# A change to a kernel

A Trainium2 kernel in raw Bass. Each change is traced through the code before it is run; then its result is given, and at the end why.

## The inputs

From the reference program:

~~~python
D_MODEL = 1024
BATCH = 1
SEQ = 256
DEPTH = 4
N_MIXERS = 3
N_FOX_LAYERS = (DEPTH + 2) // 3
N_HGRN_LAYERS = (DEPTH + 1) // 3
N_CONV_LAYERS = DEPTH // 3
FOX_HEADS = 16
FOX_HEAD_DIM = D_MODEL // FOX_HEADS
FOX_BLOCK = 128
FOX_IN_WIDTH = 3 * D_MODEL + FOX_HEADS
FORGET_BIAS_INIT = 1.0
HGRN_EXPAND = 128
HGRN_HEADS = D_MODEL // HGRN_EXPAND
HGRN_KEY_DIM = HGRN_EXPAND
HGRN_VAL_DIM = D_MODEL // HGRN_HEADS
HGRN_KEY_WIDTH = HGRN_HEADS * HGRN_KEY_DIM
HGRN_VAL_WIDTH = HGRN_HEADS * HGRN_VAL_DIM
HGRN_IN_WIDTH = 2 * HGRN_KEY_WIDTH + 2 * HGRN_VAL_WIDTH
HGRN_CHUNK = 64
CONV_WIDTH = 3
N_GROUPS = 4
EXPERTS_PER_GROUP = 8
N_EXPERTS = N_GROUPS * EXPERTS_PER_GROUP
TOP_K = 2
EXPERT_DIM = 256
DEEPNORM_ALPHA = (2 * DEPTH) ** 0.25
DEEPNORM_BETA = (8 * DEPTH) ** -0.25
LN_EPS = 1e-5
RMS_EPS = 1e-6
kernel_name = 'hybrid_fox_hgrn2_shortconv_hmoe_deepnorm'
_drawn_inputs = setup_inputs
def setup_inputs(seed: int = 0) -> dict:
    key = jax.random.key(seed)
    ks = jax.random.split(key, 22)
    d = D_MODEL
    return {
        'x': _normal(ks[0], (BATCH, SEQ, d), 1.0),
        'ln_mix_g': 1.0 + _normal(ks[1], (DEPTH, d), 0.02),
        'ln_mix_b': _normal(ks[2], (DEPTH, d), 0.02),
        'ln_ffn_g': 1.0 + _normal(ks[3], (DEPTH, d), 0.02),
        'ln_ffn_b': _normal(ks[4], (DEPTH, d), 0.02),
        'fox_w_in': _normal(ks[5], (N_FOX_LAYERS, d, FOX_IN_WIDTH), d ** -0.5),
        'fox_b_f': FORGET_BIAS_INIT + _normal(ks[6], (N_FOX_LAYERS, FOX_HEADS), 0.1),
        'fox_w_out': _normal(ks[7], (N_FOX_LAYERS, d, d), d ** -0.5 * DEEPNORM_BETA),
        'hgrn_w_in': _normal(ks[8], (N_HGRN_LAYERS, d, HGRN_IN_WIDTH), d ** -0.5),
        'hgrn_lb_logits': _normal(ks[9], (DEPTH, HGRN_KEY_WIDTH), 0.1),
        'hgrn_norm_g': 1.0 + _normal(ks[10], (N_HGRN_LAYERS, HGRN_VAL_DIM), 0.02),
        'hgrn_w_out': _normal(ks[11], (N_HGRN_LAYERS, HGRN_VAL_WIDTH, d), HGRN_VAL_WIDTH ** -0.5 * DEEPNORM_BETA),
        'conv_w_in': _normal(ks[12], (N_CONV_LAYERS, d, 3 * d), d ** -0.5),
        'conv_w': _normal(ks[13], (N_CONV_LAYERS, CONV_WIDTH, d), CONV_WIDTH ** -0.5),
        'conv_w_out': _normal(ks[14], (N_CONV_LAYERS, d, d), d ** -0.5 * DEEPNORM_BETA),
        'moe_w_group': _normal(ks[15], (DEPTH, d, N_GROUPS), d ** -0.5),
        'moe_b_group': _normal(ks[16], (DEPTH, N_GROUPS), 0.01),
        'moe_w_expert': _normal(ks[17], (DEPTH, d, N_EXPERTS), d ** -0.5),
        'moe_b_expert': _normal(ks[18], (DEPTH, N_EXPERTS), 0.01),
        'moe_w_gate': _normal(ks[19], (DEPTH, N_EXPERTS, d, EXPERT_DIM), d ** -0.5),
        'moe_w_up': _normal(ks[20], (DEPTH, N_EXPERTS, d, EXPERT_DIM), d ** -0.5),
        'moe_w_down': _normal(ks[21], (DEPTH, N_EXPERTS, EXPERT_DIM, d), EXPERT_DIM ** -0.5 * DEEPNORM_BETA),
    }
def setup_inputs(seed=0):
    import zlib
    import numpy as np
    out = dict(_drawn_inputs(seed))
    spreads = {}
    factors = {'fox_b_f': 3.877,
     'hgrn_lb_logits': 6.402,
     'hgrn_norm_g': 7.12,
     'moe_b_group': 8.0,
     'moe_b_expert': 8.0}
    for name, (base, spread) in spreads.items():
        noise = np.random.default_rng([zlib.crc32(name.encode()), seed]).standard_normal(out[name].shape)
        drawn = base * np.exp(spread * noise) if base else spread * noise
        out[name] = __import__('jax').numpy.asarray(drawn.astype(out[name].dtype))
    for name, factor in factors.items():
        out[name] = (out[name] * factor).astype(out[name].dtype)
    return out
~~~

## The kernel

This version passes the check below. Parts that the changes do not touch are left out, as marked.

~~~python
import math
from contextlib import ExitStack
import numpy as np
import concourse.bass as bass
from concourse import mybir
F32 = mybir.dt.float32
I32 = mybir.dt.int32
ACT = mybir.ActivationFunctionType
ALU = mybir.AluOpType
AX = mybir.AxisListType.X
P = 128
D = 1024
KD = D // P
T = 256
TC = T // P
DEPTH = 4
HEADS, HD = 16, 64
HH, HK = 8, 128
CW = 3
NG, EG = 4, 8
NE = NG * EG
ED = 256
FC = ED // P
HB = 512
NH = D // HB
LN_EPS, RMS_EPS = 1e-5, 1e-6
ALPHA = float((2 * DEPTH) ** 0.25)
BIG = 1e30
QE = 4
W = P // QE
NQ = NE // QE
NW = T // W
GU = 4
QU = GU + FC
# ... lines 35 to 41 stand in the diff
FREE = 1
KINDS = [layer % 3 for layer in range(DEPTH)]
IN_UNITS = {0: 6, 1: 8, 2: 6}
WEIGHTS_FIRST = {0: range(4), 1: (2, 3), 2: range(6)}
HGRN_ORDER = [2, 3, 0, 1, 4, 5, 6, 7]
MIX_UNITS = {k: n + NH for k, n in IN_UNITS.items()}
MIX_AT = [sum(MIX_UNITS[KINDS[i]] + NQ * QU for i in range(l)) for l in range(DEPTH)]
MOE_AT = [MIX_AT[l] + MIX_UNITS[KINDS[l]] for l in range(DEPTH)]
PACKED = MOE_AT[-1] + NQ * QU
# ... lines 51 to 57 stand in the diff
    for l in range(DEPTH):
        for m in range(MIX_UNITS[KINDS[l]]):
            put(("mix", l, m), order[m % RING])
# ... lines 61 to 67 stand in the diff
    return at, nth
SLOT_OF, NTH = slot_plan()
LEVELS = [64, 32, 16, 8, 4, 2, 1]
DIRECT = 3
# ... lines 72 to 74 left out
def constants():
# ... lines 76 to 92 left out
    parts["ident"] = np.eye(P)
    at, n = {}, 0
    for name, a in parts.items():
        at[name] = (n, n + a.shape[1])
        n += a.shape[1]
# ... lines 98 to 104 stand in the diff
SOON = 6
class Fills:
    def __init__(self):
        self.no, self.bank, self.drains = {}, {}, {}
        self.of = {"A": 0, "V": 0}
        self.user, self.before = {}, {}
# ... lines 111 to 116 left out
        self.before[key] = self.user.get(bank)
        self.user[bank] = key
    def mark(self, name, banks):
        self.before[name] = [self.user[b] for b in banks if b in self.user]
# ... lines 121 to 212 left out
FILLS = plan()
def build(nc, a, out):
    with ExitStack() as ctx:
        def sb(name, shape, dt=F32):
            return ctx.enter_context(nc.sbuf_tensor(name, shape, dt))
        def sem(name):
# ... lines 219 to 237 stand in the diff
        def region(t, at, shape):
            n = int(np.prod(shape))
            v = t[:, at:at + n]
            if len(shape) == 1:
                return v
# ... lines 243 to 248 stand in the diff
        o_sb = region(work, O_AT, [TC, D])
        cum = region(work, O_AT, [2, T])
# ... lines 251 to 258 stand in the diff
        nmax = region(extra, 1952, [3, TC])
        rsum = region(extra, 1958, [2, TC])
        oT = region(work, 0, [KD, T])
        affine = region(work, EARLY_AT, [2, D])
        qT = region(work, 0, [HH, T])
        kT = region(work, 2048, [HH, T])
        fg = region(work, 4096, [TC, D])
        i_sb = region(work, 6144, [TC, D])
# ... lines 267 to 269 left out
        tables = region(work, TABLES_AT, [TABLES.shape[1]])
# ... lines 271 to 275 left out
        fT = region(extra, 5120, [HH, T])
        norm_g = region(small, 384, [HK])
        ssq = region(small, 336, [TC, HH])
        ssq_t = region(small, 352, [TC, HH])
        rms = region(small, 368, [TC, HH])
        bT = region(work, 0, [KD, T])
# ... lines 282 to 294 stand in the diff
        lnv = region(small, 30, [TC])
        rstd = region(small, 32, [TC])
        nt = region(small, 34, [TC])
        nmr = region(small, 36, [TC])
        lg = region(small, 40, [TC, NG + NE])
        gm = region(small, 112, [TC])
        eq = region(small, 114, [TC, EG])
        vm4 = region(small, 130, [TC, NG])
# ... lines 303 to 307 left out
        ege = region(small, 218, [TC, NG + 1])
        gsum = region(small, 228, [TC])
        den = region(small, 230, [TC])
        w1 = region(small, 232, [TC])
        w2 = region(small, 234, [TC])
        cmax = region(small, 236, [1])
        lb_in_sb = region(small, 240, [DEPTH, KD])
        lb_e = region(small, 272, [DEPTH, KD])
# ... lines 316 to 332 stand in the diff
        bank_filled = sem("bank_filled")
        drained_by = {"A": sem("drained_act"), "V": sem("drained_dve")}
        x_ready, z_ready = [sem(f"x_ready{c}") for c in range(TC)], sem("z_ready")
# ... lines 336 to 341 stand in the diff
        fg_ready, log_ready = sem("fg_ready"), sem("log_ready")
        lbx_ready, lbe_ready, diag_ready = sem("lbx_ready"), sem("lbe_ready"), sem("diag_ready")
        sg_ready, qd_ready, kd_ready, ssq_ready, on_ready = (
            sem(n) for n in ("sg_ready", "qd_ready", "kd_ready", "ssq_ready", "on_ready"))
        ssqe_ready, rms_seed = sem("ssqe_ready"), sem("rms_seed")
        on_soon, pool_step = sem("on_soon"), sem("pool_step")
        odd_ready, level_picked = sem("odd_ready"), sem("level_picked")
        pad_set, y_conv = sem("pad_set"), sem("y_conv")
        dge_ready, ege_ready, picked_ready, most_ready = (sem(n) for n in ("dge_ready", "ege_ready", "picked_ready", "most_ready"))
        rank_ready = sem("rank_ready")
        MOE = ("sel_ready", "gathered", "xw_ready", "silu_ready", "h_ready", "hT_filled", "hT_ready",
               "y0_ready", "y1_ready", "sel_made")
        first = {n: sem(f"{n}_1") for n in MOE}
        more = {n: sem(f"{n}_n") for n in MOE + ("combined", "shifted")}
        first["unit_used"], more["unit_used"] = unit_used, sem("unit_used_n")
        more_in = [sem(f"more_in{s}") for s in range(RING)]
        out_written = sem("out_written")
        def spare(sems):
            return FREE if sems is more else 0
        def filled(key):
            return bank_filled, FILLS.no[key]
# ... lines 363 to 366 left out
            return 3 * (j // 2) + (c + 1 if j % 2 == 0 else TC + 1)
        def bank(key, n=HB, at=0):
            return psum[:, FILLS.bank[key], at:at + n]
        def landed(*unit):
# ... lines 371 to 376 stand in the diff
        def mix_used(l, m):
            kind = KINDS[l]
            if m >= IN_UNITS[kind]:
                return (half_ready, 2 * l + 1) if m == IN_UNITS[kind] else (z_ready, TC * (2 * l + 1))
            name = {0: "qqkkvv", 1: "ffqqiigg", 2: "bbcchh"}[kind][m]
            if name in "vig" or (kind == 1 and name == "f"):
                return filled((("fg" if name == "f" else name), l, m % 2, TC - 1))
            return filled((name, l, 2 * (m % 2) + 1))
# ... lines 385 to 392 left out
        def _(sp):
            def load(at, *unit):
                if unit == ("mix", 0, 0):
                    for s in range(PARTS):
                        cols = slice(s * UNIT // PARTS, (s + 1) * UNIT // PARTS)
                        sp.dma_start(slot(*unit)[:, cols], a["units"][at][:, cols]).then_inc(
                            part_in[s - 1] if s else unit_in[SLOT_OF[unit]], 16)
                elif unit[0] == "moe" and unit[2] == NQ * QU - 1:
                    for j in range(FC):
                        cols = slice(j * UNIT // FC, (j + 1) * UNIT // FC)
                        sp.dma_start(slot(*unit)[:, cols], a["units"][at][:, cols]).then_inc(
                            half_in if j else unit_in[SLOT_OF[unit]], 16)
                else:
                    sp.dma_start(slot(*unit), a["units"][at]).then_inc(unit_in[SLOT_OF[unit]], 16)
            def mixer(l):
                for m in range(MIX_UNITS[KINDS[l]]):
                    if m >= RING:
                        sp.wait_ge(*mix_used(l, m - RING))
                    elif l:
# ... lines 412 to 423 stand in the diff
                elif KINDS[l] == 0 and s in (RING, RING + 2):
                    sp.wait_ge(*(filled if s == RING else drained)(("O", l, HEADS - 1)))
                elif KINDS[l] == 2 and s == RING:
                    sp.wait_ge(z_ready, TC * (2 * l + 1))
                elif l:
                    sp.wait_ge(*moe_used(l - 1, NQ * QU - 1))
# ... lines 430 to 439 stand in the diff
                sp.wait_ge(unit_used, NQ * QU * (l + 1))
                with sp.Fori(0, NW - 1) as w:
                    with sp.Fori(0, NQ) as q:
# ... lines 443 to 450 stand in the diff
            for l in range(DEPTH):
                mixer(l)
                experts(l)
                runs = more_path(sp, l, runs, experts_more)
                sp.wait_ge(more["unit_used"], runs * (MORE * QU) + FREE)
            for c in range(TC):
                sp.wait_ge(last_ready, 2 * (c + 1))
                sp.dma_start(out[0, c * P:(c + 1) * P, :], x[:, c, :]).then_inc(out_written, 16)
            sp.wait_ge(out_written, 16 * TC)
        @block.gpsimd
        def _(pool):
            def small_loads():
                pool.dma_start(lb_in_sb, a["hgrn_lb_logits"].rearrange("r (p k) -> p r k", k=KD)).then_inc(lb_in, 16)
                pool.dma_start(b_router[:, :, 0:NG], a["moe_b_group"].partition_broadcast(P)).then_inc(b_in, 16)
                pool.dma_start(b_router[:, :, NG:], a["moe_b_expert"].partition_broadcast(P)).then_inc(b_in, 16)
# ... lines 466 to 469 left out
            def load_last_affine():
                l = DEPTH - 1
                pool.wait_ge(*moe_used(l, [v for v in range(NQ * QU) if SLOT_OF["moe", l, v] == RING][-1]))
                for g, name in enumerate(("ln_ffn_g", "ln_ffn_b")):
                    pool.dma_start(affine[:, g, :], a[name][l].partition_broadcast(P)).then_inc(last_in, 16)
# ... lines 475 to 479 left out
            def norm_soon(l):
# ... lines 481 to 490 left out
                for c in range(TC):
                    o = o_sb[:, c, 0:SOON * HK].rearrange("p (h v) -> p h v", v=HK)
                    nc.gpsimd.tensor_tensor(o, o, rms[:, c, 0:SOON].unsqueeze(2).to_broadcast([P, SOON, HK]), ALU.mult).then_inc(on_soon, 1)
            pool.dma_start(affine_t[:].rearrange("p j g k -> p (j g k)"), a["affine"]).then_inc(affine_in, 16)
            for l in range(DEPTH):
                kind, j = KINDS[l], KINDS[:l].count(KINDS[l])
                if kind == 0:
                    if l:
                        pool.wait_ge(x_ready[1], 4 * l - 2)
                    pool.dma_start(wf, a["fox_w_f"][j].rearrange("(k p) c -> p k c", p=P)).then_inc(wf_in, 16)
                    pool.dma_start(bf, a["fox_b_f"][j].partition_broadcast(P)).then_inc(wf_in, 16)
                if l == 0:
# ... lines 503 to 509 stand in the diff
                    pool.wait_ge(x_ready[1], 4 * l)
                if kind == 0:
                    nc.gpsimd.memset(qa[64:66, :, :], 1.0).then_inc(ones_set, 1)
# ... lines 513 to 516 left out
                    pool.dma_start(qa[65:66, :, :], cum[0:HEADS, 0:1, :]).then_inc(cum_in, 16)
                    pool.dma_start(ka[64:65, :, :], cum[0:HEADS, 1:2, :]).then_inc(cum_in, 16)
                elif kind == 1:
                    pool.wait_ge(log_ready, 4)
                    for h in range(HH):
# ... lines 522 to 524 left out
                        if h >= 2:
                            pool.wait_ge(*filled(("sc", l, h - 2, TC - 1)))
# ... lines 527 to 540 left out
        def _(pe):
            for s in (first["hT_filled"], more["hT_filled"], more["unit_used"], more["combined"]):
                pe.sem_inc(s, FREE)
            pe.wait_ge(const_in, 16)
            def free(key):
                before = FILLS.before[key]
                for b in before if isinstance(before, list) else [before] if before else []:
                    for part in range(len(FILLS.drains[b])):
# ... lines 549 to 555 stand in the diff
                    last = nc.tensor.transpose(bank(key, P, i * P), t, ident)
                last.then_inc(bank_filled, 1)
            def x_transposes(j, c, half):
                if j < 0:
# ... lines 560 to 562 left out
                transposes(("xT", j, c, half), [x[:, c, (4 * half + i) * P:(4 * half + i + 1) * P] for i in range(4)])
            def wait_xT(j, c, k):
                half, i = divmod(k, KD // 2)
                if i % 2 == 0 and (j >= 0 or i == 0):
                    pe.wait_ge(*drained(("xT", j, c, half), i // 2))
            def weights_unit(l, n, name, m0):
                pe.wait_ge(*landed("mix", l, n))
                w = slot("mix", l, n).rearrange("p (s k c) -> p s k c", s=HB // P, k=KD)
                for m in range(2):
                    key = (name, l, m0 + m)
                    free(key)
                    for s in range(2):
                        if (l, n) == (0, 0) and 2 * m + s:
                            pe.wait_ge(part_in[2 * m + s - 1], 16)
                        for k in range(KD):
# ... lines 578 to 580 left out
                            last = nc.tensor.matmul(bank(key, T, s * T), w[:, 2 * m + s, k, :], xT[:, k, :],
                                                    start=(k == 0), stop=(k == KD - 1))
                    last.then_inc(bank_filled, 1)
            def tokens_unit(l, n, name, h, chunks=range(TC)):
                pe.wait_ge(*landed("mix", l, n))
                w = slot("mix", l, n).rearrange("p (k c) -> p k c", k=KD)
                for c in chunks:
                    key = (name, l, h, c)
                    free(key)
                    for k in range(KD):
                        if n == 0:
                            wait_xT(2 * l - 1, c, k)
                        last = nc.tensor.matmul(bank(key), xT[:, k, c * P:(c + 1) * P], w[:, k, :],
                                                start=(k == 0), stop=(k == KD - 1))
                    last.then_inc(bank_filled, 1)
# ... lines 596 to 603 stand in the diff
                    pe.wait_ge(*landed("mix", l, n))
                    w = slot("mix", l, n).rearrange("p (k c) -> p k c", k=KD)
                    for part in [range(KD // 2), range(KD // 2, KD)] if between and h == 0 else [range(KD)]:
                        if between and h == 0 and part[0]:
                            between()
                        for c in range(TC):
                            for k in part:
                                if (h, c) == (NH - 1, TC - 1) and k >= KD - 3 and k < KD - 1:
                                    x_transposes(2 * l, 0, k - (KD - 3))
                                last = nc.tensor.matmul(psum[:, 4 + NH * c + h, :], lhs[:, k, c * P:(c + 1) * P], w[:, k, :],
                                                        start=False, stop=(k == KD - 1), skip_group_check=True)
                            if h == NH - 1:
                                last.then_inc(z_ready, 1)
                    if h == 0:
                        last.then_inc(half_ready, 1)
            def o_transposes(l, c, half):
                transposes(("oT", l, c, half), [o_sb[:, c, (4 * half + i) * P:(4 * half + i + 1) * P] for i in range(4)])
            def attention(l, j):
# ... lines 622 to 626 left out
                for c in range(TC):
                    for k in range(KD):
                        last = nc.tensor.matmul(bank(key, HEADS, c * HEADS), xT[:, k, c * P:(c + 1) * P], wf[:, k, :],
                                                start=(k == 0), stop=(k == KD - 1))
                last.then_inc(bank_filled, 1)
                for m in range(2):
                    weights_unit(l, 2 + m, "k", 2 * m)
# ... lines 634 to 642 stand in the diff
                tokens_unit(l, 5, "v", 1, [0])
                def scores(h):
                    key = ("S", l, h)
                    free(key)
                    nc.tensor.matmul(bank(key, P), qa[0:66, h, 0:P], ka[0:66, h, 0:P], start=True, stop=True)
                    nc.tensor.matmul(bank(key, T, P), qa[0:66, h, P:T], ka[0:66, h, :],
# ... lines 649 to 655 left out
                for h in range(2, HEADS + 3):
                    if AHEAD <= h < HEADS:
                        scores(h)
                    if h == HEADS + 1:
                        pe.wait_ge(*drained(("O", l, HEADS // 2 - 1)))
                        for c in range(TC):
                            o_transposes(l, c, 0)
                    if 2 <= h < HEADS + 2:
# ... lines 664 to 666 left out
                        pe.wait_ge(p_ready, j * HEADS + g + 1)
                        for i in range(3):
                            last = nc.tensor.transpose(bank(key, P, i * P), sm[:, g % 3, i * P:(i + 1) * P], ident)
                        last.then_inc(bank_filled, 1)
# ... lines 671 to 684 left out
                pe.wait_ge(*drained(("O", l, HEADS - 1)))
                for c in range(TC):
                    o_transposes(l, c, 1)
                residual([1])
                pe.wait_ge(*drained(("oT", l, 0, 1)))
                pe.wait_ge(*drained(("oT", l, 1, 1)))
                output_projection(l, oT)
            def hgrn(l):
# ... lines 693 to 698 stand in the diff
                                     start=True, stop=True).then_inc(bank_filled, 1)
                for m in range(2):
                    weights_unit(l, 2 + m, "q", 2 * m)
                for c in range(TC):
# ... lines 703 to 712 left out
                pe.wait_ge(spans_in, 16)
                pe.wait_ge(*drained(("i", l, 1, 1)))
                for h in range(HH + 2):
                    if h < HH:
                        lfh = [fg[:, c, h * P:(h + 1) * P] for c in range(TC)]
                        for c in range(TC):
                            key = ("E", l, h, c)
                            free(key)
                            nc.tensor.matmul(bank(key), lfh[c], spans[:, 0:HB], start=True, stop=True).then_inc(bank_filled, 1)
# ... lines 722 to 725 left out
                        nc.tensor.matmul(bank(key, P, 3 * P), lfh[1], tri, start=True, stop=True).then_inc(bank_filled, 1)
                    if 1 <= h <= HH:
# ... lines 728 to 734 left out
                        for c in range(TC):
# ... lines 736 to 742 left out
                            for i, m in enumerate(LEVELS[:DIRECT]):
                                for b in range(P // (2 * m)):
                                    at = 2 * m * b
                                    last = nc.tensor.matmul(psum[at:at + m, FILLS.bank[key], at + m:at + 2 * m],
# ... lines 747 to 749 left out
                            last.then_inc(bank_filled, 1)
                        key = ("dg", l, g)
                        free(key)
                        for c in range(TC):
                            last = nc.tensor.matmul(bank(key, P, c * P), kT[:, g, c * P:(c + 1) * P],
                                                    qT[:, g, c * P:(c + 1) * P], start=True, stop=True)
                        last.then_inc(bank_filled, 1)
# ... lines 757 to 781 left out
                pe.wait_ge(*drained(("oT", l, 1, 0)))
                output_projection(l, oT, last_heads)
            def convolution(l):
                for i, name in enumerate("bch"):
# ... lines 786 to 791 stand in the diff
            def gather(sems, n, par, half, to=1):
                pe.wait_ge(sems["sel_made"], n + 1)
                if to == 1:
                    pe.wait_ge(sems["xw_ready"], n * 2 + (half + FREE))
                for i in range(4):
                    for c in range(TC):
                        xk = x[:, c, (4 * half + i) * P:(4 * half + i + 1) * P]
                        last = nc.tensor.matmul(psum[:, to, i * P:(i + 1) * P], xk, sel[:, par, c, :],
                                                start=(c == 0), stop=(c == TC - 1))
                last.then_inc(sems["gathered"], 1)
            def quad(sems, n, par, slots, ahead, last_quad):
                pe.wait_ge(sems["h_ready"], n + FREE)
                for u in range(GU):
                    if u and last_quad and sems is first:
                        pe.wait_ge(sems["xw_ready"], n * 2 + (2 + FREE))
                        keep_busy(2, 1)
                    if u % (GU // 2) == 0:
                        pe.wait_ge(sems["xw_ready"], n * 2 + (u // (GU // 2) + 1 + FREE))
                    pe.wait_ge(*slots[u][1])
                    w = slots[u][0].rearrange("p (t e k f) -> p e k t f", t=2, e=QE, f=ED)
                    for kk in range(KD // GU):
                        k = u * (KD // GU) + kk
                        for e in range(QE):
                            rows = slice(W * e, W * (e + 1))
                            last = nc.tensor.matmul(psum[rows, 0, :].rearrange("p (t f) -> p t f", t=2),
                                                    xw[:, k, rows], w[:, e, kk],
                                                    start=(k == 0), stop=(k == KD - 1))
                    last.then_inc(sems["unit_used"], 1)
                if ahead:
                    gather(sems, n + 1, 1 - par, 0)
                pe.wait_ge(sems["h_ready"], n + (1 + FREE))
# ... lines 823 to 826 left out
                for c in range(TC):
                    last = nc.tensor.transpose(psum[:, 3, (FC + c) * P:(FC + c + 1) * P], selg[:, par, c, :], ident)
                last.then_inc(sems["hT_filled"], 1)
                if ahead:
                    gather(sems, n + 1, 1 - par, 1)
                pe.wait_ge(sems["hT_ready"], n + 1)
# ... lines 833 to 838 stand in the diff
                            pe.wait_ge(half_in, 16 * (n // NQ + 1))
                        for e in range(QE):
                            rows = slice(W * e, W * (e + 1))
                            last = nc.tensor.matmul(psum[rows, 2 + h, :], hT[:, j, rows], w[:, e, j],
                                                    start=(j == 0), stop=(j == FC - 1))
                    last.then_inc(sems["unit_used"], 1)
                def combine(h):
                    pe.wait_ge(sems[("y0_ready", "y1_ready")[h]], n + (1 + FREE))
                    for c in range(TC):
                        last = nc.tensor.matmul(psum[:, 4 + NH * c + h, :], hT[:, FC + c, :], y_sb[:, h * HB:(h + 1) * HB],
                                                start=False, stop=last_quad, skip_group_check=True)
                        if last_quad and sems is first and h == NH - 1:
                            last.then_inc(z_ready, 1)
                    if last_quad and sems is first and h == 0:
                        last.then_inc(half_ready, 1)
                    return last
                if last_quad:
# ... lines 856 to 858 left out
                    last = combine(1)
                else:
                    for h in range(NH):
                        down(h)
                        last = combine(h)
                if sems is more:
                    last.then_inc(more["combined"], 1)
            def experts(l):
                gather(first, l * NQ, 0, 0)
                gather(first, l * NQ, 0, 1, 2)
                for q in range(NQ):
                    units = [("moe", l, q * QU + u) for u in range(QU)]
# ... lines 871 to 881 left out
            for l in range(DEPTH):
# ... lines 883 to 890 left out
                for c in range(TC):
# ... lines 892 to 894 left out
                    for k in (0, 1, 4, 5, 2, 3, 6, 7):
                        wait_xT(2 * l, c, k)
                        last = nc.tensor.matmul(bank(("logits", l), NG + NE, c * 64), xT[:, k, c * P:(c + 1) * P],
# ... lines 898 to 904 stand in the diff
                pe.wait_ge(picked_ready, l + 1)
                nc.tensor.matmul(bank(key, NE), strict, picked[:, 0, :], start=True, stop=True)
                nc.tensor.matmul(bank(key, 2 * NE, NE), ones, picked[:, 0, :].unsqueeze(1).to_broadcast([P, 2, NE]),
                                 start=True, stop=False)
                nc.tensor.matmul(bank(key, NE, NE), strict, picked[:, 1, :], start=False, stop=False)
                nc.tensor.matmul(bank(key, NE, 2 * NE), ones, picked[:, 1, :], start=False, stop=True).then_inc(bank_filled, 1)
                keep_busy(1, FILLS.bank["logits", l])
# ... lines 912 to 920 left out
        def _(act):
# ... lines 922 to 926 left out
            def drain(key, dst, src, func=ACT.Copy, **kw):
                act.wait_ge(*filled(key))
# ... lines 929 to 931 left out
            def x_drains(j, chunks):
                for c in chunks:
                    for half in range(2):
                        key = ("xT", j, c, half)
                        if j < 0:
                            drain(key, xT[:, 4 * half:4 * half + 4, 0:P], bank(key).rearrange("p (k t) -> p k t", k=4))
                            continue
                        if X_DRAINS(j, c, half) == "AA":
                            act.wait_ge(*filled(key))
# ... lines 941 to 1009 left out
            def hgrn(l):
# ... lines 1011 to 1021 left out
                for c in range(TC):
                    for half in range(2):
                        key = ("kT", l, c, half)
                        act.wait_ge(*filled(key))
                        heads, tokens = slice(4 * half, 4 * half + 4), slice(c * P, (c + 1) * P)
                        gates = bank(key).rearrange("p (k t) -> p k t", k=4)
                        nc.scalar.activation(fT[:, heads, tokens], gates, ACT.Copy)
                        nc.scalar.activation(kT[:, heads, tokens], gates, ACT.Copy, scale=-1.0, bias=1.0).then_inc(drained_by["A"], 1)
                        f = fg[:, c, half * HB:(half + 1) * HB]
                        nc.scalar.activation(f, f, ACT.Ln).then_inc(log_ready, 1)
                for name, to, func in (("i", i_sb, ACT.Copy), ("g", sg_sb, ACT.Silu)):
                    for h in range(NH):
                        for c in range(TC):
                            drain((name, l, h, c), to[:, c, h * HB:(h + 1) * HB], bank((name, l, h, c)), func)
                nc.scalar.preload_act_table_set("natural_log_exp_and_others")
                for h in range(HH + 2):
# ... lines 1038 to 1047 left out
                    if h >= 2:
                        g = h - 2
                        act.wait_ge(*filled(("pv", l, g)))
# ... lines 1051 to 1065 left out
            def tokens(l, sems, n, par, half, at=1):
                act.wait_ge(sems["gathered"], n * 2 + half + 1)
                for i in range(4):
                    ins = scaled(2 * l, 4 * half + i, xw[:, 4 * half + i, :], psum[:, at, i * P:(i + 1) * P])
# ... lines 1070 to 1076 stand in the diff
                act.wait_ge(sems["unit_used"], n * QU + (QU + spare(sems)))
                nc.scalar.activation(y_sb[:, HB:D], psum[:, 3, :], ACT.Copy).then_inc(sems["y1_ready"], 1)
            def experts(l):
                tokens(l, first, l * NQ, 0, 0)
                tokens(l, first, l * NQ, 0, 1, 2)
                with act.Fori(0, NQ // 2 - 1) as i:
# ... lines 1083 to 1093 left out
            act.wait_ge(affine_in, 16)
            for sems in (first, more):
                act.sem_inc(sems["xw_ready"], FREE)
                act.sem_inc(sems["y1_ready"], FREE)
# ... lines 1098 to 1105 stand in the diff
                    attention(l, KINDS[:l].count(0))
                elif KINDS[l] == 1:
                    hgrn(l)
                else:
# ... lines 1110 to 1118 left out
        def _(dve):
# ... lines 1120 to 1127 left out
            def x_drains(j, chunks):
                for c in chunks:
                    for half in range(2):
                        key = ("xT", j, c, half)
                        if j < 0:
                            dve.wait_ge(*filled(key))
# ... lines 1134 to 1136 left out
                        if X_DRAINS(j, c, half) == "VV":
                            dve.wait_ge(*filled(key))
# ... lines 1139 to 1143 left out
            def o_drains(l):
                key = ("oT", l, 1, 1)
                dve.wait_ge(*filled(key))
                v.tensor_copy(oT[:, 4:8, P:T], bank(key).rearrange("p (k t) -> p k t", k=4)).then_inc(drained_by["V"], 1)
# ... lines 1148 to 1378 left out
            def router(l):
# ... lines 1380 to 1383 left out
                v.tensor_tensor(lg, bank(key, P).rearrange("p (c e) -> p c e", c=TC)[:, :, 0:NG + NE],
                                b_router[:, l, :].unsqueeze(1).to_broadcast([P, TC, NG + NE]), ALU.add).then_inc(drained_by["V"], 1)
# ... lines 1386 to 1395 left out
                v.tensor_tensor(picked, a1, a2, ALU.add).then_inc(picked_ready, 1)
                step(v.tensor_tensor(m2, m2, og, ALU.mult))
                v.tensor_reduce(dge[:, :, NG], m2, AX, ALU.add).then_inc(dge_ready, 1)
                key = ("rank", l)
                dve.wait_ge(*filled(key))
                v.scalar_tensor_tensor(out=rank, in0=bank(key, TC * NE).rearrange("p (c e) -> p c e", c=TC), scalar=1.0,
                                       in1=picked, op0=ALU.add, op1=ALU.mult).then_inc(rank_ready, 1)
                v.tensor_reduce(cmax, bank(key, NE, 2 * NE), AX, ALU.max).then_inc(drained_by["V"], 1)
                dve.wait_ge(rank_ready, l + 1)
            def gate_values(l):
                dve.wait_ge(*drained(("rank", l)))
                v.tensor_scalar(most[:, l:l + 1], cmax, float(WINDOW_LIMIT), None, ALU.is_gt).then_inc(most_ready, 1)
# ... lines 1408 to 1415 left out
            def select(sems, n, e0, par, between=None):
                if sems is first:
# ... lines 1418 to 1420 left out
                v.tensor_tensor(s, over(rank[:, :, bass.ds(e0, QE)], W),
                                iota.unsqueeze(1).unsqueeze(1).to_broadcast([P, TC, QE, W]),
                                ALU.is_equal).then_inc(sems["sel_made"], 1)
                if between is not None:
                    gate_values(between)
                dve.wait_ge(sems["sel_made"], n + 1)
                v.tensor_tensor(g, s, over(gates[:, :, bass.ds(e0, QE)], W), ALU.mult).then_inc(sems["sel_ready"], 1)
            def quad(sems, n, ahead):
# ... lines 1429 to 1435 stand in the diff
                v.tensor_copy(y_sb[:, 0:HB], psum[:, 2, :]).then_inc(sems["y0_ready"], 1)
            def experts(l):
                n0 = l * NQ
                select(first, n0, 0, 0, l)
                with dve.Fori(0, NQ // 2 - 1) as i:
                    for par in range(2):
                        quad(first, i * 2 + (n0 + par),
# ... lines 1443 to 1446 left out
            def experts_more(l, runs):
                dve.wait_ge(z_ready, TC * (2 * l + 2))
                with dve.Fori(0, NW - 1) as w:
                    v.tensor_scalar(rank, rank, float(-W), None, ALU.add).then_inc(more["shifted"], 1)
# ... lines 1451 to 1456 left out
            for sems in (first, more):
                dve.sem_inc(sems["h_ready"], FREE)
                dve.sem_inc(sems["y0_ready"], FREE)
            x_drains(-1, [1])
            dve.wait_ge(affine_in, 16)
# ... lines 1462 to 1477 left out
def packed(inputs):
    units = np.empty((PACKED, P, UNIT), np.float32)
    w_in = {0: inputs["fox_w_in"], 1: inputs["hgrn_w_in"], 2: inputs["conv_w_in"]}
    w_out = {0: inputs["fox_w_out"], 1: inputs["hgrn_w_out"], 2: inputs["conv_w_out"]}
    for l in range(DEPTH):
# ... lines 1483 to 1492 left out
        moe = units[MOE_AT[l]:MOE_AT[l] + NQ * QU].reshape(NQ, QU, P, UNIT)
# ... lines 1494 to 1517 left out
~~~

## The check

Each version is built for the chip and then run in the instruction-level simulator with its race detector on. The run must end, and the outputs must be finite and agree with the reference within bounds. A version can fail by a data race, a semaphore race, a deadlock, NaN or inf, wrong values, a read of memory that it has not written, or a refusal by the build. The simulator fills memory that was never written with NaN and refuses most reads of bytes that still belong to an earlier tile. The race detector takes semaphore waits and drains, with what follows from them, as order. Queue order serves between TensorE's matmuls and transposes, except in the row-tile case below; on another engine it does not order a compute instruction's write after an earlier compute instruction's read, whatever the distance. It also counts as data races, when nothing orders them, two engines on one PSUM bank and 32-partition quadrant, reads included; two matmuls from different row tiles of one tiling mode into one bank and quadrant; and two Pool instructions in which different Q7 cores both read or both write the same 16 partitions, the cores being counted from each operand's start partition. A wait on an engine's compute instruction covers its earlier compute instructions. Most reads of SBUF or PSUM bytes last written under another tensor's name are refused, padding included.

## Change 1, to the kernel above

~~~diff
--- before.py
+++ after.py
@@ -35,7 +35,7 @@
 UNIT = 4096
 RING = 6
 EARLY = 5
-SLOTS = RING + EARLY
+SLOTS = RING + EARLY + 1
 PARTS = 4
 WINDOW_LIMIT = W
 MORE = (NW - 1) * NQ
@@ -51,7 +51,7 @@
 def slot_plan():
     at, nth, held = {}, {}, [0] * SLOTS
     order = list(range(RING))
-    e0, e1, e2, e3, e4 = range(RING, SLOTS)
+    e0, e1, e2, e3, e4, last = range(RING, SLOTS)
     def put(unit, slot):
         held[slot] += 1
         at[unit], nth[unit] = slot, held[slot]
@@ -61,7 +61,7 @@
         r = [order[k] for k in range(RING)]
         cycle = {0: r[2:] + [e3, e4, e0, e2, e1] + r[:2],
                  1: r[4:] + r[:2] + [e0, e1, e2, e3, e4] + r[2:4],
-                 2: [e1, e2, e3, e4] + r[2:] + [r[0], e0, r[1]]}[KINDS[l]]
+                 2: [e1, e2, e3, e4] + r[2:] + [r[0], e0, r[1]]}[KINDS[l]] + [last]
         for v in range(NQ * QU):
             put(("moe", l, v), cycle[v % SLOTS])
         order = [s for s in (cycle * 2)[NQ * QU % SLOTS:][:SLOTS] if s < RING]
@@ -98,7 +98,10 @@
     tables = np.concatenate(spans[:SUMMED] + [i > j] + [sum(masks[:DIRECT + 1])] + masks[DIRECT + 1:], 1).astype(np.float32)
     return np.concatenate([np.asarray(a, np.float32) for a in parts.values()], 1), at, tables
 CONST, CONST_AT, TABLES = constants()
-EARLY_AT = 4688
+MIXER_TABLES = CONST_AT["iota"][0]
+SHARED = KD * T + MIXER_TABLES + KD * (NG + NE)
+MOE_SCRATCH = UNIT - SHARED
+EARLY_AT = 4960
 O_AT = 10240
 TABLES_AT = EARLY_AT + (EARLY - 1) * UNIT
 AHEAD = 3
@@ -219,19 +222,19 @@
             return ctx.enter_context(nc.semaphore(name))
         ring = sb("ring", [P, RING, UNIT])
         x = sb("x", [P, TC, D])
-        xT = sb("xT", [P, KD, T])
         affine_t = sb("affine_t", [P, 2 * DEPTH, 2, KD])
-        const = sb("const", [P, CONST.shape[1]])
-        work = sb("work", [P, EARLY_AT + EARLY * UNIT])
+        const = sb("const", [P, CONST.shape[1] - MIXER_TABLES])
+        memory = sb("memory", [P, SHARED + EARLY_AT + EARLY * UNIT])
+        work = memory[:, SHARED:]
         extra = work[:, O_AT + TC * D:]
         small = sb("small", [P, 512])
-        w_router = sb("w_router", [P, KD, NG + NE])
         b_router = sb("b_router", [P, DEPTH, NG + NE])
         taps = sb("taps", [P, CW, KD])
-        most = sb("most", [P, DEPTH], I32)
         psum = ctx.enter_context(nc.psum_tensor("psum", [P, 8, HB], F32))
+        mixer_tables = memory[:, KD * T:KD * T + MIXER_TABLES]
         def table(name):
-            return const[:, CONST_AT[name][0]:CONST_AT[name][1]]
+            first, end = CONST_AT[name]
+            return mixer_tables[:, first:end] if end <= MIXER_TABLES else const[:, first - MIXER_TABLES:end - MIXER_TABLES]
         ident, ones, tri, strict = (table(n) for n in ("ident", "ones", "tri", "strict"))
         ln_eps = table("eps")
         alpha_i, causal, iota, rev = (table(n) for n in ("alpha", "causal", "iota", "rev"))
@@ -243,6 +246,8 @@
             names = "abcd"[:len(shape)]
             spec = f"p ({' '.join(names)}) -> p {' '.join(names)}"
             return v.rearrange(spec, **{k: s for k, s in zip(names[:-1], shape[:-1])})
+        xT = region(memory, 0, [KD, T])
+        w_router = region(memory, KD * T + MIXER_TABLES, [KD, NG + NE])
         qa = region(work, 0, [HEADS, T])
         ka = region(work, 4096, [HEADS, T])
         v_sb = region(work, 8192, [TC, D])
@@ -251,8 +256,8 @@
         lf = region(work, O_AT + 512, [TC, HEADS])
         lf_t = region(work, O_AT + 544, [TC, HEADS])
         lf_z = region(work, O_AT + 576, [TC, HEADS])
-        wf = region(work, 4544, [KD, HEADS])
-        bf = region(work, 4672, [HEADS])
+        wf = region(work, EARLY_AT - KD * HEADS, [KD, HEADS])
+        bf = region(small, 176, [HEADS])
         sm = region(extra, 0, [3, 384])
         pT = region(extra, 1152, [2, 384])
         psums = region(extra, 1920, [HEADS, TC])
@@ -282,13 +287,17 @@
         PADT = T + CW - 1
         zT = region(work, 2048, [KD, PADT])
         yT = region(work, 2048 + KD * PADT, [KD, T])
-        xw = region(work, 0, [KD, P])
-        sel = region(work, 1024, [2, TC, P])
-        selg = region(work, 1536, [2, TC, P])
-        silu_g = region(work, 2048, [ED])
-        h_sb = region(work, 2304, [ED])
-        hT = region(work, 2560, [FC + TC, P])
-        y_sb = region(work, 3072, [D])
+        scratch = work[:, MOE_SCRATCH:EARLY_AT]
+        xw = region(scratch, 0, [KD, P])
+        sel = region(scratch, 1024, [2, TC, P])
+        selg = region(scratch, 1536, [2, TC, P])
+        h_sb = region(scratch, 2048, [ED])
+        hT = region(scratch, 2304, [FC + TC, P])
+        rank = region(scratch, 2816, [TC, NE])
+        gates = region(scratch, 2880, [TC, NE])
+        y_sb = region(scratch, 2944, [D])
+        picked, a1, a2, le, ranks = (region(scratch, 2944 + i * TC * NE, [TC, NE]) for i in range(5))
+        most = small[:, 192:192 + DEPTH].bitcast(I32)
         stats = region(small, 0, [TC, 2, 6])
         mv = region(small, 24, [TC, 2])
         ve = region(small, 28, [TC])
@@ -316,17 +325,10 @@
         lb_m = region(small, 304, [KD])
         lb_s = region(small, 312, [KD])
         lb_v = region(small, 320, [KD])
-        picked = region(work, 4096, [TC, NE])
-        gates = region(work, 4160, [TC, NE])
-        rank = region(work, 4224, [TC, NE])
-        a1 = region(work, 4288, [TC, NE])
-        a2 = region(work, 4352, [TC, NE])
-        le = region(work, 4416, [TC, NE])
-        ranks = region(work, 4480, [TC, NE])
         const_in, b_in, w_r_in, wf_in, taps_in, lb_in, cum_in, norm_in = (
             sem(n) for n in ("const_in", "b_in", "w_r_in", "wf_in", "taps_in", "lb_in", "cum_in", "norm_in"))
         x_in = [sem(f"x_in{c}") for c in range(TC)]
-        affine_in, last_in, tables_in, spans_in = (sem(n) for n in ("affine_in", "last_in", "tables_in", "spans_in"))
+        affine_in, last_in, tables_in, spans_in, soon_in = (sem(n) for n in ("affine_in", "last_in", "tables_in", "spans_in", "soon_in"))
         unit_in = [sem(f"unit_in{s}") for s in range(SLOTS)]
         part_in, half_in = [sem(f"part_in{s}") for s in range(1, PARTS)], sem("half_in")
         unit_used, half_ready = sem("unit_used"), sem("half_ready")
@@ -336,6 +338,7 @@
         nmr_ready, last_ready = sem("nmr_ready"), sem("last_ready")
         var_ready, seed_ready = sem("var_ready"), sem("seed_ready")
         ones_set = sem("ones_set")
+        residual_made = sem("residual_made")
         dve_step, act_step = sem("dve_step"), sem("act_step")
         lfz_ready, lfe_ready, lf_ready = sem("lfz_ready"), sem("lfe_ready"), sem("lf_ready")
         nmax_ready, p_ready = sem("nmax_ready"), sem("p_ready")
@@ -371,6 +374,8 @@
             return unit_in[SLOT_OF[unit]], 16 * NTH[unit]
         def slot(*unit):
             n = SLOT_OF[unit]
+            if n == SLOTS - 1:
+                return memory[:, 0:UNIT]
             return ring[:, n, :] if n < RING else region(work, EARLY_AT + (n - RING) * UNIT, [UNIT])
         def moe_used(l, v):
             return unit_used, NQ * QU * l + v + 1
@@ -412,12 +417,19 @@
                         before = [v for v in range(NQ * QU) if SLOT_OF["moe", l - 1, v] == SLOT_OF["mix", l, m]][-1]
                         sp.wait_ge(*moe_used(l - 1, before))
                     load(MIX_AT[l] + m, "mix", l, m)
-                    if KINDS[l] == 1 and m == RING - 1:
+                    if l and m == RING - 1:
                         sp.wait_ge(*moe_used(l - 1, NQ * QU - 1))
-                        sp.dma_start(tables, a["tables"]).then_inc(spans_in, 16)
-            def slot_freed(l, v):
+                        sp.dma_start(mixer_tables, a["const"][:, 0:MIXER_TABLES]).then_inc(tables_in, 16)
+                        if KINDS[l] == 1:
+                            sp.dma_start(tables, a["tables"]).then_inc(spans_in, 16)
+            def first_load(l, v):
                 s = SLOT_OF["moe", l, v]
-                if s < RING:
+                if s == SLOTS - 1:
+                    sp.wait_ge(residual_made, l + 1)
+                    sp.dma_start(slot("moe", l, v)[:, 0:KD * T], a["units"][MOE_AT[l] + v][:, 0:KD * T]).then_inc(soon_in, 16)
+                    sp.wait_ge(*filled(("rank", l)))
+                    sp.dma_start(slot("moe", l, v)[:, KD * T:], a["units"][MOE_AT[l] + v][:, KD * T:]).then_inc(unit_in[s], 16)
+                elif s < RING:
                     sp.wait_ge(*mix_used(l, [m for m in range(MIX_UNITS[KINDS[l]]) if SLOT_OF["mix", l, m] == s][-1]))
                 elif KINDS[l] == 1 or (KINDS[l] == 0 and s == RING + 1):
                     sp.wait_ge(*filled(("oT", l, TC - 1, 1)))
@@ -430,10 +442,11 @@
             def experts(l):
                 for v in range(NQ * QU):
                     if v < SLOTS:
-                        slot_freed(l, v)
+                        first_load(l, v)
                     else:
                         sp.wait_ge(*moe_used(l, v - SLOTS))
-                    load(MOE_AT[l] + v, "moe", l, v)
+                    if v != SLOTS - 1:
+                        load(MOE_AT[l] + v, "moe", l, v)
             def load_quad(l, q, u, to, into):
                 sp.dma_start(to, a["units"][bass.ds(q * QU + (MOE_AT[l] + u), 1)].rearrange("n p c -> p (n c)")).then_inc(into, 16)
             def experts_more(l, runs):
@@ -443,8 +456,7 @@
                         sp.wait_ge(more["unit_used"], runs * (MORE * QU) + w * (NQ * QU) + q * QU + FREE)
                         for u in range(QU):
                             load_quad(l, q, u, ring[:, u, :], more_in[u])
-            first_const = CONST_AT["ident"][0]
-            sp.dma_start(const[:, first_const:], a["const"][:, first_const:]).then_inc(const_in, 16)
+            sp.dma_start(const[:], a["const"][:, MIXER_TABLES:]).then_inc(const_in, 16)
             for c in range(TC):
                 sp.dma_start(x[:, c, :], a["x"][0, c * P:(c + 1) * P, :]).then_inc(x_in[c], 16)
             runs = 0
@@ -503,7 +515,7 @@
                     pool.wait_ge(part_in[-1], 16)
                     small_loads()
                 if l:
-                    pool.wait_ge(*filled(("logits", l - 1)))
+                    pool.wait_ge(*moe_used(l - 1, NQ * QU - 1))
                 pool.dma_start(w_router[:, :, 0:NG], a["moe_w_group"][l].rearrange("(k p) c -> p k c", p=P)).then_inc(w_r_in, 16)
                 pool.dma_start(w_router[:, :, NG:], a["moe_w_expert"][l].rearrange("(k p) c -> p k c", p=P)).then_inc(w_r_in, 16)
                 if l:
@@ -549,7 +561,7 @@
                         pe.wait_ge(*drained(b, part))
             def keep_busy(n, bank_no):
                 for _ in range(n):
-                    nc.tensor.matmul(psum[:, bank_no, :], ident, const[:, 0:HB], start=True, stop=True)
+                    nc.tensor.matmul(psum[:, bank_no, :], ident, ident.unsqueeze(1).to_broadcast([P, HB // P, P]), start=True, stop=True)
             def transposes(key, parts):
                 free(key)
                 for i, t in enumerate(parts):
@@ -596,8 +608,9 @@
             def residual(chunks=range(TC)):
                 for c in chunks:
                     for k in range(KD):
-                        nc.tensor.matmul(psum[:, 4 + NH * c + k // 4, k % 4 * P:(k % 4 + 1) * P], xT[:, k, c * P:(c + 1) * P], alpha_i,
-                                         start=(k % 4 == 0), stop=False, skip_group_check=True)
+                        last = nc.tensor.matmul(psum[:, 4 + NH * c + k // 4, k % 4 * P:(k % 4 + 1) * P], xT[:, k, c * P:(c + 1) * P], alpha_i,
+                                                start=(k % 4 == 0), stop=False, skip_group_check=True)
+                return last
             def output_projection(l, lhs, between=None):
                 for h in range(NH):
                     n = IN_UNITS[KINDS[l]] + h
@@ -634,9 +647,9 @@
                 key = ("cum", l)
                 free(key)
                 pe.wait_ge(lf_ready, j + 1)
-                pe.wait_ge(tables_in, 16)
+                pe.wait_ge(tables_in, 16 * (l + 1))
                 nc.tensor.matmul(psum[0:HEADS, FILLS.bank[key], 0:T], lf[:, 0, :],
-                                 const[:, CONST_AT["tri"][0]:CONST_AT["ones"][1]], start=True, stop=False)
+                                 mixer_tables[:, CONST_AT["tri"][0]:CONST_AT["ones"][1]], start=True, stop=False)
                 nc.tensor.matmul(psum[0:HEADS, FILLS.bank[key], P:T], lf[:, 1, :], tri,
                                  start=False, stop=True).then_inc(bank_filled, 1)
                 tokens_unit(l, 4, "v", 0)
@@ -693,6 +706,7 @@
                 for m in range(2):
                     tokens_unit(l, m, "fg", m)
                 pe.wait_ge(diag_ready, 1)
+                pe.wait_ge(tables_in, 16 * (l + 1))
                 for h in range(NH):
                     free(("lb", l, h))
                     nc.tensor.matmul(bank(("lb", l, h)), ones, lb_diag.rearrange("p m k -> p (m k)")[:, h * HB:(h + 1) * HB],
@@ -786,6 +800,7 @@
                     for m in range(2):
                         weights_unit(l, 2 * i + m, name, 2 * m)
                 free(("z banks", l))
+                pe.wait_ge(tables_in, 16 * (l + 1))
                 residual()
                 pe.wait_ge(y_conv, 4)
                 output_projection(l, yT)
@@ -833,6 +848,8 @@
                 pe.wait_ge(sems["y0_ready"], n + FREE)
                 def down(h):
                     pe.wait_ge(*slots[GU + h][1])
+                    if sems is first and n % NQ * QU + GU + h == SLOTS - 1:
+                        pe.wait_ge(soon_in, 16 * (n // NQ + 1))
                     w = slots[GU + h][0].rearrange("p (j e c) -> p e j c", e=QE, j=FC)
                     for j in range(FC):
                         if j and h == NH - 1 and last_quad and sems is first:
@@ -898,7 +915,8 @@
                                                 w_router[:, k, :], start=(k == 0), stop=(k == KD - 1))
                     if c == TC - 1:
                         last.then_inc(bank_filled, 1)
-                    residual([c])
+                    last = residual([c])
+                last.then_inc(residual_made, 1)
                 keep_busy(2, FILLS.bank["xT", 2 * l, 1, 0])
                 key = ("rank", l)
                 free(key)
@@ -1070,7 +1088,7 @@
                 ins.then_inc(sems["xw_ready"], 1)
             def quad(l, sems, n, par, ahead):
                 act.wait_ge(sems["unit_used"], n * QU + (GU + spare(sems)))
-                nc.scalar.activation(silu_g, psum[:, 0, 0:ED], ACT.Silu).then_inc(sems["silu_ready"], 1)
+                nc.scalar.activation(h_sb, psum[:, 0, 0:ED], ACT.Silu).then_inc(sems["silu_ready"], 1)
                 if ahead:
                     tokens(l, sems, n + 1, 1 - par, 0)
                     tokens(l, sems, n + 1, 1 - par, 1)
@@ -1098,8 +1116,7 @@
             nc.scalar.preload_act_table_set("natural_log_exp_and_others")
             x_drains(-1, [0])
             act.wait_ge(part_in[-1], 16)
-            first_const = CONST_AT["ident"][0]
-            act.dma_start(const[:, 0:first_const], a["const"][:, 0:first_const]).then_inc(tables_in, 16)
+            act.dma_start(mixer_tables, a["const"][:, 0:MIXER_TABLES]).then_inc(tables_in, 16)
             runs = 0
             for l in range(DEPTH):
                 if KINDS[l] == 0:
@@ -1429,7 +1446,7 @@
                 if ahead:
                     ahead()
                 dve.wait_ge(sems["silu_ready"], n + 1)
-                v.tensor_tensor(h_sb, silu_g, psum[:, 0, ED:2 * ED], ALU.mult).then_inc(sems["h_ready"], 1)
+                v.tensor_tensor(h_sb, h_sb, psum[:, 0, ED:2 * ED], ALU.mult).then_inc(sems["h_ready"], 1)
                 dve.wait_ge(sems["hT_filled"], n + (1 + FREE))
                 v.tensor_copy(hT, psum[:, 3, :].rearrange("p (i s) -> p i s", i=FC + TC)).then_inc(sems["hT_ready"], 1)
                 dve.wait_ge(sems["unit_used"], n * QU + (GU + 1 + spare(sems)))
~~~

### Trace

1. The diff, hunk by hunk.
- `SLOTS` goes 11 to 12. `slot_plan` gains `last`, appended to each `cycle`.
- `MIXER_TABLES`, `SHARED` and `MOE_SCRATCH` are new, and `EARLY_AT` goes 4688 to 4960.
- `const` shrinks. `memory` holds xT, mixer tables, w_router and work. `table()` splits between the two.
- xT and w_router become regions of `memory`.
- `wf` moves to `EARLY_AT - 128`, and `bf` to small 176.
- MoE buffers move into `scratch`, `silu_g` folds into `h_sb`, and `most` is a bitcast of small.
- Semaphores `soon_in` and `residual_made` are added.
- `slot()` maps slot 11 to `memory[:, 0:4096]`.
- SP reloads the tables for each l > 0. `first_load` splits slot 11's first fill in two.
- Pool's w_router load now waits on `moe_used(l-1, 47)`.
- `keep_busy` reads ident. The PE waits `tables_in` at 16*(l+1) and `soon_in`.
- ACT loads `mixer_tables` at the start. ACT and DVE use `h_sb` in place.

2. Slot arithmetic. NQ = 8 and QU = 6, so a layer has 48 units, and 48 % 12 = 0. Slot 11 takes v = 11, 23, 35 and 47. Unit 11 is quad 1, index 5, which is GU + h with h = 1. In `down(1)` the test `n % NQ * QU + GU + h == SLOTS - 1` gives 6 + 5 = 11, so the PE waits `soon_in` at 16*(l+1) there, together with `landed`. Both parts of the first fill are covered. v = 23 waits `moe_used(l, 11)`. v = 47 uses the two-part `half_in` load. The counts agree: `NTH` rises four per layer, and `unit_in[11]` receives one 16 per fill.

3. Does slot 11's first fill overwrite live data? Columns 0:2048 are xT. They are loaded after `residual_made`, whose increment is on the last residual matmul, after the logits matmuls in PE order. The Trainium skill's TensorE page says that matmuls complete in program order. Columns 2048 onward wait for `filled(("rank", l))`, which follows the `strict` and `ones` reads and the logits reads of `w_router`. The later `keep_busy` reads only ident, which is the last table and lies in `const`. Closed.

4. Table reload. After unit 47 of layer l-1, SP loads `mixer_tables` with increment 16. ACT's first load gives 16, then layers 1, 2 and 3 give 32, 48 and 64, matching `16 * (l + 1)`. Fox, HGRN and conv each wait on it before `tri`, `ones` or `alpha_i`. The load is issued at m = 5, before the wait on `mix_used(l, 0)`, so it depends only on MoE progress and adds no cycle. The w_router load now waits `moe_used(l-1, 47)`, after slot 11's last reader.

5. Scratch bounds. `MOE_SCRATCH` is 4096 - 2048 - 288 - `MIXER_TABLES`, which is 1760 - `MIXER_TABLES`. Scratch must hold 2944 + 1024 = 3968 columns, up to work column 4960. That needs `MOE_SCRATCH` <= 992, or `MIXER_TABLES` >= 768, six 128-column tables. Lines 76 to 92 are left out, so the number is not visible, but 4960 is exactly 992 + 3968, which agrees with 768. On that figure slot 11 ends at work column 992 and scratch starts there.

6. MoE overlays. `picked`, `a1`, `a2`, `le` and `ranks` take scratch 2944 to 3264, under `y_sb`. The PE reads `picked` for rank before the bank fill, and DVE's `scalar_tensor_tensor` reads it before `rank_ready`. The first `y_sb` write comes after quad 0's matmuls, which need sel from DVE after those reads. ACT's `y_sb` half is scratch 3456 to 3968, clear of these five. Closed.

7. `h_sb` in place. ACT writes silu, DVE waits `silu_ready` and multiplies in place, and the PE transposes it. ACT's next silu waits for the next quad's `unit_used`, incremented by PE matmuls behind those transposes. `h_sb` has no unordered pair.

8. Space. Apart from CONST, the old total is 24576 + 2048 + 2048 + 128 + 25168 + 512 + 288 + 144 + 24 + 4 = 54940 words. The new one is 24576 + 2048 + 128 + 2336 + 25440 + 512 + 144 + 24 = 55208. Growth is 268 words, 1072 bytes; the full total cannot be formed from the printed lines.

9. Does the moved `wf` meet anything new? `wf = region(work, EARLY_AT - KD * HEADS, ...)` covers work columns 4960 - 128 = 4832 to 4960. `scratch = work[:, MOE_SCRATCH:EARLY_AT]` and `y_sb = region(scratch, 2944, [D])`. With `MOE_SCRATCH` = 992, `y_sb` is 3936 to 4960, so `wf` is exactly `y_sb[:, 896:1024]`. Before the change `wf` was 4544 to 4672, beyond `y_sb` (3072 to 4096) and beyond `ranks`, which ended at 4544. It shared nothing with the MoE buffers.

10. When is `wf` loaded? Pool does `if l: pool.wait_ge(x_ready[1], 4 * l - 2)` and then `pool.dma_start(wf, ...)`. For l = 3 the value is 10. The norm code is left out, but the layer total is fixed by the later `pool.wait_ge(x_ready[1], 4 * l)`, which guards the `qa` memset over work 0 and so must mean that layer l-1 is finished. Two norms per layer give two increments each, as `last_ready, 2 * (c + 1)` also has two per chunk. So 10 is the mixer norm of layer 2, before its experts. The old placement fits this: conv's `yT` covers 4112 to 6160, so `wf` had to wait only for the mixer.

11. The collision. Layer 2's experts run after x_ready 10. ACT runs `nc.scalar.activation(y_sb[:, HB:D], psum[:, 3, :], ACT.Copy)` for each of 8 quads, writing columns up to 4960. The PE reads them in `combine(1)`. No ACT or PE wait in the MoE names `wf_in`, and Pool's DMA waits on no `unit_used`. The diff raises the w_router wait to `moe_used(l-1, 47)`, but that wait stands after the `wf` load. DMA write and ACT write are unordered. If the DMA lands early, `y_sb` data also replaces the forget weights that layer 3 multiplies with xT.

12. Layer 0's `wf` load has no earlier MoE and is consumed before `ka` is drained, so only l = 3 is exposed. `bf` at small 176 to 192 and `most` at 192 to 196 sit in gaps of the printed regions; lines 303 to 307 are left out there.

13. Forecast. The slot, table and scratch changes trace clean. The `wf` load for layer 3 overlaps `y_sb` during layer 2's experts, with no wait between them on any schedule. The race detector should report it before wrong values are compared. The one inference is the meaning of `x_ready` 4l - 2.

Verdict before the run: it fails with a data race (chance of passing: 8 in 100).

### Result

The version passed the check. It also gave the right result on a Trainium2 chip.

## Why change 1 passed

A near version failed with a data race:

~~~text
RaceCondition: Single-core race (core 0)
WRITE(memory) without proper synchronization with prior op READ(memory) which is PE instruction #427, but this WRITE is only synchronized with PE instructions through #426. The current op is SDMA packets on HWDGE queue of SP (qSPDynamicHW) engines 0,1,2,3,4,5,6,7,8,9,10,11,12,13,14,15 (#25 on engine 0).
Prior Instruction I-1601 :  PE Matmult out=[dt.float32@psum_set+3072:[[4096, 128], [1, 128]]] in=[dt.float32@memory_set+2432:[[28672, 128], [1, 128]], dt.float32@memory_set+128:[[28672, 128], [1, 128]]] start_tensor_calc=True stop_tensor_calc=False tile_size=(128, 128) tile_position=(0, 0) 
[cut]
~~~

From that version to this one:

~~~diff
--- before.py
+++ after.py
@@ -339,4 +339,5 @@
         var_ready, seed_ready = sem("var_ready"), sem("seed_ready")
         ones_set = sem("ones_set")
+        residual_made = sem("residual_made")
         dve_step, act_step = sem("dve_step"), sem("act_step")
         lfz_ready, lfe_ready, lf_ready = sem("lfz_ready"), sem("lfe_ready"), sem("lf_ready")
@@ -425,5 +426,5 @@
                 s = SLOT_OF["moe", l, v]
                 if s == SLOTS - 1:
-                    sp.wait_ge(*filled(("logits", l)))
+                    sp.wait_ge(residual_made, l + 1)
                     sp.dma_start(slot("moe", l, v)[:, 0:KD * T], a["units"][MOE_AT[l] + v][:, 0:KD * T]).then_inc(soon_in, 16)
                     sp.wait_ge(*filled(("rank", l)))
@@ -608,6 +609,7 @@
                 for c in chunks:
                     for k in range(KD):
-                        nc.tensor.matmul(psum[:, 4 + NH * c + k // 4, k % 4 * P:(k % 4 + 1) * P], xT[:, k, c * P:(c + 1) * P], alpha_i,
-                                         start=(k % 4 == 0), stop=False, skip_group_check=True)
+                        last = nc.tensor.matmul(psum[:, 4 + NH * c + k // 4, k % 4 * P:(k % 4 + 1) * P], xT[:, k, c * P:(c + 1) * P], alpha_i,
+                                                start=(k % 4 == 0), stop=False, skip_group_check=True)
+                return last
             def output_projection(l, lhs, between=None):
                 for h in range(NH):
@@ -914,5 +916,6 @@
                     if c == TC - 1:
                         last.then_inc(bank_filled, 1)
-                    residual([c])
+                    last = residual([c])
+                last.then_inc(residual_made, 1)
                 keep_busy(2, FILLS.bank["xT", 2 * l, 1, 0])
                 key = ("rank", l)
~~~

The riskiest place is the first fill of slot 11, which lands on `memory[:, 0:UNIT]`, over xT, the mixer tables and `w_router`. The xT half waits on `sp.wait_ge(residual_made, l + 1)`. The rest waits on `filled(("rank", l))`, whose matmuls follow every residual on the PE. The Trainium skill's TensorE page says matmuls complete in program order, so an increment on the last residual matmul covers all of them.

The near version waited on `filled(("logits", l))`. In the loop that increment sits on the last logits matmul of chunk 1, and `residual([c])` comes after it. The message fits exactly: ordered through #426, unordered with #427. Its output `psum_set+3072` is bank 6, which is 4 + 2 * 1, and its operands are `memory_set+128` (xT, k = 0, chunk 1) and `memory_set+2432` (`alpha_i`). That is the first residual of chunk 1, whose xT columns the SP load would overwrite.

Against the MoE buffers, the `wf` load is safe by placement. The message's row of 28672 words gives SHARED = 28672 - 4960 - 20480 = 3232, so `MIXER_TABLES` is 3232 - 2048 - 288 = 896 and `MOE_SCRATCH` is 864. Scratch data ends at 864 + 3968 = 4832, exactly `EARLY_AT - KD * HEADS`, where `wf` begins. The deciding rule comes from the message and the skill page.

The trace in hindsight. Step 5 went wrong. It took `MIXER_TABLES` as 768 because "4960 is exactly 992 + 3968", treating a fit as a value. Step 9 then placed `y_sb` at 3936 to 4960, and step 11 built the race on it. With 896, `y_sb` is work 3808 to 4832 and `wf` is 4832 to 4960, with no shared word.

The printed `wf = region(work, EARLY_AT - KD * HEADS, [KD, HEADS])` offered a second exact fit: 864 + 3968 + 128 = 4960, with seven 128-column tables. Step 9 had the very numbers that show this one keeps `wf` apart, as the old layout did, and should have weighed it. Step 13's overlap of `wf` with `y_sb` rested wholly on that guess, so its forecast of a race fell with it. Its "The one inference is the meaning of `x_ready` 4l - 2" was also false, since the value of `MIXER_TABLES` was a second inference and the one that decided the verdict. Step 10's reading of the wait as coming before layer 2's experts may stand, but it does no harm with disjoint columns.

Step 3 closed the real risk correctly, and the totals in step 8 recount to a growth of 268 words.

To carry over. When a change packs buffers against a size that is not shown, test every size that makes the layout fit exactly before calling two regions overlapping. When a load reuses an operand's bytes, check that its wait follows the last matmul that reads them.
